# A change to a kernel

A Trainium2 kernel in Tile. Each change is traced through the code before it is run; then its result is given, and at the end why.

## The inputs

From the reference program:

~~~python
D_MODEL = 1024
BATCH = 1
SEQ = 256
DEPTH = 2
N_A = DEPTH // 2
N_B = DEPTH - N_A
CONV_W = 3
N_HEADS = 16
HEAD_DIM = D_MODEL // N_HEADS
ATT_DIM = N_HEADS * HEAD_DIM
MOBA_BLOCK = 256
MOBA_TOP_K = 3
Q_CHUNK = 128
N_BUCKETS = 32
MAX_EXACT = N_BUCKETS // 2
REL_MAX_DIST = 128
D_FF = 2816
FFN_CONV_W = 3
EPS = 1e-6
NEG = -1e30
kernel_name = "yoco_shortconv_moba_convglu"
_drawn_inputs = setup_inputs
def setup_inputs(seed: int = 0) -> dict:
    key = jax.random.key(seed)
    ks = jax.random.split(key, 20)
    f32 = jnp.float32
    nrm = lambda k, shape, sc: (jax.random.normal(k, shape, f32) * sc)
    gain = lambda k, shape: 1.0 + 0.05 * jax.random.normal(k, shape, f32)
    return {
        "x": jax.random.normal(ks[0], (BATCH, SEQ, D_MODEL), f32),
        "a_norm": gain(ks[1], (N_A, D_MODEL)),
        "a_w_in": nrm(ks[2], (N_A, D_MODEL, 3 * D_MODEL), D_MODEL ** -0.5),
        "a_conv": nrm(ks[3], (N_A, CONV_W, D_MODEL), CONV_W ** -0.5),
        "a_w_out": nrm(ks[4], (N_A, D_MODEL, D_MODEL), D_MODEL ** -0.5),
        "kv_norm": gain(ks[5], (D_MODEL,)),
        "w_k": nrm(ks[6], (D_MODEL, ATT_DIM), D_MODEL ** -0.5),
        "w_v": nrm(ks[7], (D_MODEL, ATT_DIM), D_MODEL ** -0.5),
        "b_norm": gain(ks[8], (N_B, D_MODEL)),
        "b_w_q": nrm(ks[9], (N_B, D_MODEL, ATT_DIM), D_MODEL ** -0.5),
        "b_w_o": nrm(ks[10], (N_B, ATT_DIM, D_MODEL), ATT_DIM ** -0.5),
        "rel_bias": nrm(ks[11], (N_BUCKETS, N_HEADS), 0.5),
        "f_norm": gain(ks[12], (DEPTH, D_MODEL)),
        "f_w_up": nrm(ks[13], (DEPTH, D_MODEL, 2 * D_FF), D_MODEL ** -0.5),
        "f_conv": nrm(ks[14], (DEPTH, FFN_CONV_W, 2 * D_FF), FFN_CONV_W ** -0.5),
        "f_conv_b": nrm(ks[15], (DEPTH, 2 * D_FF), 0.02),
        "f_w_down": nrm(ks[16], (DEPTH, D_FF, D_MODEL), D_FF ** -0.5),
        "final_norm": gain(ks[17], (D_MODEL,)),
    }
def setup_inputs(seed=0):
    import zlib
    import numpy as np
    out = dict(_drawn_inputs(seed))
    spreads = {}
    factors = {'kv_norm': 5.23, 'b_norm': 8.0, 'f_conv_b': 3.465}
    for name, (base, spread) in spreads.items():
        noise = np.random.default_rng([zlib.crc32(name.encode()), seed]).standard_normal(out[name].shape)
        drawn = base * np.exp(spread * noise) if base else spread * noise
        out[name] = __import__('jax').numpy.asarray(drawn.astype(out[name].dtype))
    for name, factor in factors.items():
        out[name] = (out[name] * factor).astype(out[name].dtype)
    return out
~~~

## The kernel

This version passes the check below. Lines that stand in the diff are not repeated here, as marked.

~~~python
import math
from contextlib import ExitStack
import numpy as np
import concourse.bass as bass
import concourse.tile as tile
from concourse import mybir
from concourse._compat import with_exitstack
from concourse.masks import make_identity
F32 = mybir.dt.float32
F32R = mybir.dt.float32r
I32 = mybir.dt.int32
AF = mybir.ActivationFunctionType
OP = mybir.AluOpType
S = 256
D = 1024
KT = D // 128
NH = 16
FF = 2816
FJ = FF // 128
EPS = 1e-6
NEG = -1e30
N_BUCKETS = 32
MAX_EXACT = 16
REL_MAX_DIST = 128
BIG = 2 * KT * 128
# ... lines 26 to 31 stand in the diff
def yoco_kernel(ctx: ExitStack, tc: tile.TileContext, t: dict, out: bass.AP):
# ... lines 33 to 140 stand in the diff
    ones = const.tile([128, 128], F32, name="ones")
    G.memset(ones, 1.0)
    def par(c, k=0):
        return pk[:, c + k:c + k + 1]
    def mm3(o, wh, wl, xh, xl, start, stop):
        PE.matmul(o, wh, xh, start=start, stop=False, skip_group_check=True)
# ... lines 147 to 198 stand in the diff
            PE.matmul(ps[:, c:c + 1], sq[:, 2, c * 128:(c + 1) * 128], ones[:, 0:1],
                      start=(c == 0), stop=True, skip_group_check=True)
# ... lines 201 to 220 stand in the diff
    ext_d = dram.tile([NH, 384], F32, name="ext_d")
# ... lines 222 to 360 stand in the diff
                PE.matmul(o, xvh[:, k, tok], wh[:, k, 0, :], start=(k == 0 and c == 0), stop=False,
                          skip_group_check=True)
# ... lines 363 to 507 stand in the diff
                         / np.float32(math.log(REL_MAX_DIST / MAX_EXACT))
                         * np.float32(N_BUCKETS - MAX_EXACT)).astype(np.int32)
    return np.where(n < MAX_EXACT, n, np.minimum(large, N_BUCKETS - 1))
def _hot():
    b = _buckets()
    h = np.zeros((33, 384), np.float32)
    for i in range(384):
        d = min(i - 127, S - 1)
        h[b[d] if d >= 0 else 32, i] = -1.0
    return h
def _lay_out(i):
    a = {k: np.asarray(v) for k, v in i.items()}
    c = np.ascontiguousarray
    kpc = lambda w: w.reshape(KT, 128, -1)
    cols = lambda v: v.reshape(-1, 128).T
    r = {}
    r["xT"] = c(a["x"][0].T.reshape(KT, 128, S).transpose(1, 0, 2))
    win = kpc(a["a_w_in"][0]).reshape(KT, 128, 3, KT, 128)
    r["w_mc"] = c(win[:, :, 1:3].transpose(3, 1, 0, 2, 4)).reshape(KT, 128, BIG)
    r["w_mb"] = c(win[:, :, 0].transpose(2, 1, 0, 3)).reshape(KT, 128, SMALL)
    r["w_mo"] = c(a["a_w_out"][0].reshape(KT, 128, D))
    up = a["f_w_up"].reshape(2, KT, 128, 2, FJ, 128)
    r["w_up"] = c(up.transpose(0, 4, 2, 1, 3, 5)).reshape(2, FJ, 128, BIG)
    r["w_dn"] = c(a["f_w_down"].reshape(2, FJ, 128, D))
    r["w_v"] = c(kpc(a["w_v"]).reshape(KT, 128, 4, 256).transpose(2, 1, 0, 3)).reshape(4, 128, BIG)
    qk = np.stack([kpc(a["b_w_q"][0]).reshape(KT, 128, KT, 128), kpc(a["w_k"]).reshape(KT, 128, KT, 128)], 3)
    r["w_qk"] = c(qk.transpose(2, 1, 0, 3, 4)).reshape(KT, 128, BIG)
    r["w_o"] = c(a["b_w_o"][0].reshape(KT, 128, D))
    r["pk"] = c(np.concatenate([
        cols(a["a_norm"][0]), cols(a["kv_norm"]), cols(a["b_norm"][0]),
        cols(a["f_norm"].reshape(-1)), cols(a["final_norm"]),
# ... lines 539 to 544 stand in the diff
def kernel(**inputs):
    import concourse.bacc as _bacc
    from concourse.bass_utils import run_bass_kernel_spmd as _run
    arrays = _lay_out(inputs)
# ... lines 549 to 557 stand in the diff
~~~

## The check

Each version is built for the chip and then run in the instruction-level simulator with its race detector on. The run must end, and the outputs must be finite and agree with the reference within bounds. A version can fail by a data race, a semaphore race, a deadlock, NaN or inf, wrong values, a read of memory that it has not written, or a refusal by the build. The simulator fills memory that was never written with NaN and refuses most reads of bytes that still belong to an earlier tile. Tile gives a tile its slot at its first write; tiles of one tag take their slots in the order in which the code first writes them, while other ready work may be reordered; a deadlock over slots is found when the kernel is built.

## Change 1, to the kernel above

~~~diff
--- before.py
+++ after.py
@@ -26,6 +26,7 @@
 SMALL = KT * 128
 P_AN, P_KVN, P_BN, P_FN, P_FIN, P_CONV, P_FCW, P_FCB = 0, 8, 16, 24, 40, 48, 72, 336
 P_ALL = 424
+OUT_SHAPE = (S, D)
 def f32(ap):
     return ap.bitcast(F32)
 @with_exitstack
@@ -33,108 +34,87 @@
     nc = tc.nc
     V, A, G, PE = nc.vector, nc.scalar, nc.gpsimd, nc.tensor
     const = ctx.enter_context(tc.tile_pool(name="const", bufs=1))
-    wpool = ctx.enter_context(tc.tile_pool(name="wpool", bufs=3))
+    wpool = ctx.enter_context(tc.tile_pool(name="wpool", bufs=1))
     act = ctx.enter_context(tc.tile_pool(name="act", bufs=2))
     tmp = ctx.enter_context(tc.tile_pool(name="tmp", bufs=2))
     dram = ctx.enter_context(tc.tile_pool(name="dram", bufs=1, space=bass.MemoryType.DRAM))
     psum = ctx.enter_context(tc.tile_pool(name="psum", bufs=1, space=bass.MemoryType.PSUM))
     ctx.enter_context(tc.manual_schedule())
-    units = []
+    RAW_BUFS = {"B": 3, "S": 2}
+    by_tag = {"B": [], "S": []}
+    ptr = {"B": [0, 0], "S": [0, 0]}
     class Unit:
-        def __init__(self, src, n):
+        def __init__(self, src, n, slots=(0, 1, 2)):
             self.src, self.n, self.tag = src, n, "B" if n == BIG else "S"
             self.raw = self.hi = self.lo = None
             self.used = False
-            self.at = sum(u.tag == self.tag for u in units)
-            units.append(self)
-        def load(self, parts=1):
-            self.raw = wpool.tile([128, self.n], F32, name="raw" + self.tag, bufs=3)
-            for q in range(parts):
-                c = slice(q * self.n // parts, (q + 1) * self.n // parts)
-                nc.sync.dma_start(self.raw[:, c], self.src[:, c])
-        def split_hi(self, parts=1):
-            self.hi = wpool.tile([128, self.n], F32R, name="hi" + self.tag, bufs=HI_BUFS[self.tag])
-            for q in range(parts):
-                c = slice(q * self.n // parts, (q + 1) * self.n // parts)
-                A.activation(self.hi[:, c], self.raw[:, c], AF.Copy)
-        def split_lo(self, parts=1):
-            self.lo = wpool.tile([128, self.n], F32R, name="lo" + self.tag, bufs=LO_BUFS[self.tag])
-            for q in range(parts):
-                c = slice(q * self.n // parts, (q + 1) * self.n // parts)
-                V.tensor_sub(self.lo[:, c], self.raw[:, c], f32(self.hi[:, c]))
+            mine = by_tag[self.tag]
+            self.at = len(mine)
+            last = {s: max([u.at for u in mine if u.slot == s], default=-1) for s in slots}
+            self.slot = min(slots, key=lambda s: (last[s], s))
+            self.prev = mine[last[self.slot]] if last[self.slot] >= 0 else None
+            mine.append(self)
+        def load(self, part=0, parts=1):
+            if self.raw is None:
+                self.raw = wpool.tile([128, self.n], F32, name="raw" + self.tag, bufs=RAW_BUFS[self.tag])
+            c = slice(part * self.n // parts, (part + 1) * self.n // parts)
+            nc.sync.dma_start(self.raw[:, c], self.src[:, c])
+        def split_hi(self, part=0, parts=1):
+            if self.hi is None:
+                self.hi = wpool.tile([128, self.n], F32R, name=f"hi{self.tag}{self.slot}")
+            c = slice(part * self.n // parts, (part + 1) * self.n // parts)
+            A.activation(self.hi[:, c], self.raw[:, c], AF.Copy)
+        def split_lo(self, part=0, parts=1):
+            if self.lo is None:
+                self.lo = wpool.tile([128, self.n], F32R, name=f"lo{self.tag}{self.slot}")
+            c = slice(part * self.n // parts, (part + 1) * self.n // parts)
+            V.tensor_sub(self.lo[:, c], self.raw[:, c], f32(self.hi[:, c]))
         def v(self, part, m):
             return part.rearrange("p (a m c) -> p a m c", m=m, c=self.n // (m * KT))
-    HI_BUFS = {"B": 2, "S": 2}
-    LO_BUFS = {"B": 2, "S": 2}
-    MC = [None] * KT
-    MB = [None] * KT
-    MO = [None] * KT
-    UP = [[None] * FJ for _ in range(2)]
-    DN = [[None] * FJ for _ in range(2)]
+    def hi(tag, parts=1):
+        n = ptr[tag][0]
+        if n < len(by_tag[tag]) and (by_tag[tag][n].prev is None or by_tag[tag][n].prev.used):
+            for q in range(parts):
+                by_tag[tag][n].split_hi(q, parts)
+            ptr[tag][0] += 1
+    def lo(tag, parts=1):
+        n = ptr[tag][1]
+        if n < ptr[tag][0]:
+            for q in range(parts):
+                by_tag[tag][n].split_lo(q, parts)
+            ptr[tag][1] += 1
+            if n + RAW_BUFS[tag] < len(by_tag[tag]):
+                by_tag[tag][n + RAW_BUFS[tag]].load()
+    MC = [Unit(t["w_mc"][j], BIG) for j in range(KT)]
+    MB, MO = [], []
     for j in range(KT):
-        MC[j] = Unit(t["w_mc"][j], BIG)
-        MB[j] = Unit(t["w_mb"][j], SMALL)
-        if j >= 1:
-            MO[j - 1] = Unit(t["w_mo"][j - 1], SMALL)
-    MO[KT - 1] = Unit(t["w_mo"][KT - 1], SMALL)
-    def ffn_units(layer):
-        for i in range(FJ + 2):
-            if i < FJ:
-                UP[layer][i] = Unit(t["w_up"][layer, i], BIG)
-            if i >= 2:
-                DN[layer][i - 2] = Unit(t["w_dn"][layer, i - 2], SMALL)
-    ffn_units(0)
-    WV = [Unit(t["w_v"][n], BIG) for n in range(4)]
-    QK = [Unit(t["w_qk"][j], BIG) for j in range(KT)]
+        MB.append(Unit(t["w_mb"][j], SMALL))
+        if j >= 2:
+            MO.append(Unit(t["w_mo"][j - 2], SMALL))
+    MO += [Unit(t["w_mo"][j], SMALL) for j in (KT - 2, KT - 1)]
+    UP, DN = [None, None], [None, None]
+    UP[0] = [Unit(t["w_up"][0, i], BIG) for i in range(FJ)]
+    DN[0] = [Unit(t["w_dn"][0, i], SMALL) for i in range(FJ)]
+    heads = [("v", 0), ("v", 1), ("v", 2)] + [("q", j) for j in range(KT)] + [("v", 3)]
+    WH = {k: Unit(t["w_v" if k[0] == "v" else "w_qk"][k[1]], BIG, (0, 1)) for k in heads}
     WO = [Unit(t["w_o"][j], SMALL) for j in range(KT)]
-    ffn_units(1)
-    by_tag = {g: [u for u in units if u.tag == g] for g in "BS"}
-    micro = []
-    for n, u in enumerate(units):
-        if n == 0:
-            micro.append((u, "hi"))
-        if n + 1 < len(units):
-            micro.append((units[n + 1], "hi"))
-        micro.append((u, "lo"))
-    state = {"m": 0}
-    def allowed():
-        u, what = micro[state["m"]]
-        bufs = (HI_BUFS if what == "hi" else LO_BUFS)[u.tag]
-        return u.at < bufs or by_tag[u.tag][u.at - bufs].used
-    def advance():
-        u, what = micro[state["m"]]
-        state["m"] += 1
-        parts = 4 if u is units[0] else 1
-        if what == "hi":
-            u.split_hi(parts)
-        else:
-            u.split_lo(parts)
-            if u.at + 3 < len(by_tag[u.tag]):
-                by_tag[u.tag][u.at + 3].load()
-    def fill(k=1):
-        while k and state["m"] < len(micro) and allowed():
-            advance()
-            k -= 1
-    def need(u):
-        while u.lo is None:
-            assert allowed()
-            advance()
+    UP[1] = [Unit(t["w_up"][1, i], BIG, (0, 1) if i < 2 else (0, 1, 2)) for i in range(FJ)]
+    DN[1] = [Unit(t["w_dn"][1, i], SMALL) for i in range(FJ)]
     xT = act.tile([128, KT, S], F32, name="xres", bufs=1)
     pk = const.tile([128, P_ALL], F32, name="pk")
     nc.scalar.dma_start(pk[:, :P_FCW], t["pk"][:, :P_FCW])
-    u0 = units[0]
-    u0.raw = wpool.tile([128, BIG], F32, name="rawB", bufs=3)
     for q in range(4):
         nc.sync.dma_start(xT[:, 2 * q:2 * q + 2, :], t["xT"][:, 2 * q:2 * q + 2, :])
-        c = slice(q * BIG // 4, (q + 1) * BIG // 4)
-        nc.sync.dma_start(u0.raw[:, c], u0.src[:, c])
-    first = [u for u in units if u.at < 3 and u is not u0]
-    for u in first:
-        u.load()
+        MC[0].load(q, 4)
+        MB[0].load(q, 4)
+    for q in range(4):
+        MC[1].load(q, 4)
+    MB[1].load()
+    MC[2].load()
     nc.scalar.dma_start(pk[:, P_FCW:], t["pk"][:, P_FCW:])
-    rb = const.tile([33, NH], F32, name="rb")
+    rb = tmp.tile([33, NH], F32, name="rb", bufs=1)
     nc.scalar.dma_start(rb, t["rb"])
-    hot = const.tile([33, 384], F32, name="hot")
+    hot = tmp.tile([33, 384], F32, name="hot", tag="sc", bufs=3)
     nc.scalar.dma_start(hot, t["hot"])
     ident = const.tile([128, 128], F32, name="ident")
     make_identity(nc, ident)
@@ -147,52 +127,79 @@
         PE.matmul(o, wh, xl, start=False, stop=False, skip_group_check=True)
         PE.matmul(o, wl, xh, start=False, stop=stop, skip_group_check=True)
     def up_step(u, o, xh, xl, m, ks=range(KT)):
-        need(u)
+        assert u.lo is not None
         wh, wl = u.v(u.hi, m), u.v(u.lo, m)
         for k in ks:
             for i in range(m):
                 mm3(o[:, i, :], wh[:, k, i, :], wl[:, k, i, :], xh[:, k, :], xl[:, k, :],
                     start=(k == 0 and i == 0), stop=(k == KT - 1))
-        if ks[-1] == KT - 1:
+        u.used = ks[-1] == KT - 1
+    def down_bank(u, b, acc, hh, hl, first, last):
+        for m in (2 * b, 2 * b + 1):
+            mm3(acc[b][:, m % 2, :], u.hi[:, m * 128:(m + 1) * 128], u.lo[:, m * 128:(m + 1) * 128],
+                hh, hl, start=(first and m % 2 == 0), stop=last)
+    def token_bank(u, b, acc, hh, hl, first, last):
+        tok, f = slice(b // 2 * 128, b // 2 * 128 + 128), slice(b % 2 * 512, b % 2 * 512 + 512)
+        o = acc[b].rearrange("p a s -> p (a s)")
+        PE.matmul(o, hh[:, tok], u.hi[:, f], start=first, stop=False, skip_group_check=True)
+        PE.matmul(o, hh[:, tok], u.lo[:, f], start=False, stop=False, skip_group_check=True)
+        PE.matmul(o, hl[:, tok], u.hi[:, f], start=False, stop=last, skip_group_check=True)
+    def down_step(u, acc, h, first=False, bank=down_bank):
+        assert u.lo is not None
+        for b in range(4):
+            bank(u, b, acc, *h, first, False)
+        u.used = True
+    def down_last(u2, acc, h2, bank=down_bank):
+        for b in range(4):
+            for n in range(2):
+                assert u2[n].lo is not None
+                bank(u2[n], b, acc, *h2[n], False, n == 1)
+        for u in u2:
             u.used = True
-    def down_step(u, acc, hh, hl, first, last):
-        need(u)
-        for m in range(KT):
-            mm3(acc[m // 2][:, m % 2, :], u.hi[:, m * 128:(m + 1) * 128], u.lo[:, m * 128:(m + 1) * 128],
-                hh, hl, start=(first and m % 2 == 0), stop=last)
-        u.used = True
-    def acc_banks():
-        return [psum.tile([128, 2, S], F32, name="acc", bufs=4) for _ in range(4)]
+    def acc_bank():
+        return psum.tile([128, 2, S], F32, name="acc", bufs=4)
     def up_bank():
         return psum.tile([128, 2, S], F32, name="up", bufs=3)
-    def scaled(x, gain, k, xh, xl):
-        A.activation(xh[:, k, :], x[:, k, :], AF.Identity, scale=par(gain, k))
-        V.scalar_tensor_tensor(xl[:, k, :], x[:, k, :], par(gain, k), f32(xh[:, k, :]),
-                               op0=OP.mult, op1=OP.subtract)
     def rev(a):
         return a[..., ::-1]
+    def same(a):
+        return a
     def parts_tiles():
         return (act.tile([128, KT, S], F32R, name="xh", tag="xh"), act.tile([128, KT, S], F32R, name="xl", tag="xl"))
-    def boundary(acc, xo, gain, order=lambda a: a):
-        xn = xo
-        xh, xl = parts_tiles()
-        for q in range(4):
-            if acc is not None:
-                V.tensor_add(xn[:, 2 * q:2 * q + 2, :], acc[q], xo[:, 2 * q:2 * q + 2, :])
-            for k in (2 * q, 2 * q + 1):
-                A.activation(xh[:, k, :], order(xn[:, k, :]), AF.Identity, scale=par(gain, k))
-            for k in (2 * q, 2 * q + 1):
-                V.scalar_tensor_tensor(xl[:, k, :], order(xn[:, k, :]), par(gain, k), f32(xh[:, k, :]),
-                                       op0=OP.mult, op1=OP.subtract)
-        return xn, xh, xl
-    def square_sum(xn, order=lambda a: a):
-        sq = act.tile([128, KT, S], F32, name="sq", tag="oh", bufs=1)
-        for q in range(4):
-            A.activation(sq[:, 2 * q:2 * q + 2, :], xn[:, 2 * q:2 * q + 2, :], AF.Square)
+    def scaled_hi(x, gain, ks, xh, order=same):
+        for k in ks:
+            A.activation(xh[:, k, :], order(x[:, k, :]), AF.Identity, scale=par(gain, k))
+    def scaled_lo(x, gain, ks, xh, xl, order=same):
+        for k in ks:
+            V.scalar_tensor_tensor(xl[:, k, :], order(x[:, k, :]), par(gain, k), f32(xh[:, k, :]),
+                                   op0=OP.mult, op1=OP.subtract)
+    def squares(x, sq, q):
+        A.activation(sq[:, 2 * q:2 * q + 2, :], x[:, 2 * q:2 * q + 2, :], AF.Square)
+    def sum_squares(sq, order=same):
         V.tensor_add(sq[:, 0:4, :], sq[:, 0:4, :], sq[:, 4:8, :])
         V.tensor_add(sq[:, 0:2, :], sq[:, 0:2, :], sq[:, 2:4, :])
         V.tensor_add(sq[:, 2, :], order(sq[:, 0, :]), order(sq[:, 1, :]))
-        return sq
+    def square_tile():
+        return act.tile([128, KT, S], F32, name="sq", tag="oh", bufs=1)
+    def boundary(acc, x, gain, order=same):
+        xh, xl = parts_tiles()
+        sq = square_tile()
+        for q in range(5):
+            if q < 4:
+                V.tensor_add(x[:, 2 * q:2 * q + 2, :], acc[q], x[:, 2 * q:2 * q + 2, :])
+                scaled_hi(x, gain, (2 * q, 2 * q + 1), xh, order)
+            if q:
+                scaled_lo(x, gain, (2 * q - 2, 2 * q - 1), xh, xl, order)
+                squares(x, sq, q - 1)
+        lo("B")
+        sum_squares(sq, order)
+        return xh, xl, sq
+    def rsqrt(ms, y, a):
+        V.tensor_scalar(y.bitcast(I32), ms.bitcast(I32), -0.5, float(0x5F3759DF), op0=OP.mult, op1=OP.add)
+        for _ in range(3):
+            V.tensor_mul(a, y, y)
+            V.scalar_tensor_tensor(a, a, -0.5, ms, op0=OP.mult, op1=OP.mult)
+            V.scalar_tensor_tensor(y, a, 1.5, y, op0=OP.add, op1=OP.mult)
     def rstd_cols(sq):
         ps = psum.tile([128, 512], F32, name="misc", bufs=1)
         for c in range(2):
@@ -201,20 +208,15 @@
         w = tmp.tile([128, 8], F32, name="nw")
         ms, y, a = w[:, 0:2], w[:, 2:4], w[:, 4:6]
         V.tensor_scalar(ms, ps[:, 0:2], 1.0 / D, EPS, op0=OP.mult, op1=OP.add)
-        V.tensor_scalar(y.bitcast(I32), ms.bitcast(I32), -0.5, float(0x5F3759DF), op0=OP.mult, op1=OP.add)
-        for _ in range(4):
-            V.tensor_mul(a, y, y)
-            V.tensor_mul(a, a, ms)
-            V.tensor_scalar(a, a, -0.5, 1.5, op0=OP.mult, op1=OP.add)
-            V.tensor_mul(y, y, a)
-        dg = tmp.tile([128, 2, 128], F32, name="dg", bufs=1)
+        rsqrt(ms, y, a)
+        dg = tmp.tile([128, 2, 128], F32, name="dg", tag="bias")
         for c in range(2):
             V.tensor_scalar(dg[:, c, :], ident, y[:, c:c + 1], None, op0=OP.mult)
         return y, dg
-    def rstd_rows(dg, scales, orders=(lambda a: a,)):
+    def rstd_rows(dg, scales=(1.0,), orders=(same,)):
         ps = psum.tile([128, 512], F32, name="misc", bufs=1)
         PE.matmul(ps[:, :S], ones, dg.rearrange("p c s -> p (c s)"), start=True, stop=True)
-        r = act.tile([128, len(scales), S], F32, name="rr")
+        r = act.tile([128, 2, S], F32, name="rr", bufs=1)
         for n, s in enumerate(scales):
             A.activation(r[:, n, :], orders[n](ps[:, :S]), AF.Copy, scale=s)
         return r
@@ -222,139 +224,189 @@
     def bias_table():
         ps = psum.tile([128, 512], F32, name="misc", bufs=1)
         PE.matmul(ps[:NH, :384], rb, hot, start=True, stop=True)
-        e = tmp.tile([NH, 384], F32, name="ext", bufs=1)
-        V.tensor_copy(e, ps[:NH, :384])
-        nc.sync.dma_start(ext_d, e)
+        e = tmp.tile([NH, 384], F32, name="ext", tag="pr", bufs=4)
+        A.activation(e, ps[:NH, :384], AF.Copy)
+        nc.scalar.dma_start(ext_d, e)
     def bias_pair(j):
-        b = tmp.tile([128, 2, S], F32, name="bias", bufs=2)
+        b = tmp.tile([128, 2, S], F32, name="bias", tag="bias")
         nc.sync.dma_start(b, bass.AP(tensor=ext_d.tensor, offset=ext_d.offset + 2 * j * 384,
                                      ap=[[1, 128], [384, 2], [1, S]]))
         return b
-    def conv_tail(o, u, w):
-        V.scalar_tensor_tensor(o[:, 1:], u[:, :S - 1], w(1), o[:, 1:], op0=OP.mult, op1=OP.add)
-        V.scalar_tensor_tensor(o[:, 2:], u[:, :S - 2], w(0), o[:, 2:], op0=OP.mult, op1=OP.add)
-    def split_act(src, tag, shape, bufs=3):
+    def split_act(src, tag, shape, bufs):
         h = tmp.tile(shape, F32R, name="sh", tag=tag + "h", bufs=bufs)
-        lo = tmp.tile(shape, F32R, name="sl", tag=tag + "l", bufs=bufs)
-        A.activation(h, src, AF.Copy)
-        fill(1)
-        V.tensor_sub(lo, src, f32(h))
-        return h, lo
-    _, xh, xl = boundary(None, xT, P_AN)
-    sq = square_sum(xT)
+        lw = tmp.tile(shape, F32R, name="sl", tag=tag + "l", bufs=bufs)
+        return (h, lw), lambda: A.activation(h, src, AF.Copy), lambda: V.tensor_sub(lw, src, f32(h))
+    def tap(o, u, w, back):
+        V.scalar_tensor_tensor(o[:, back:], u[:, :S - back], w, o[:, back:], op0=OP.mult, op1=OP.add)
     mc, mb, z = {}, {}, {}
+    xh, xl = parts_tiles()
+    mc[0], mb[0] = up_bank(), acc_bank()
+    for q in range(4):
+        scaled_hi(xT, P_AN, (2 * q, 2 * q + 1), xh)
+        scaled_lo(xT, P_AN, (2 * q, 2 * q + 1), xh, xl)
+        for u in (MC[0], MB[0]):
+            u.split_hi(q, 4)
+            u.split_lo(q, 4)
+        up_step(MC[0], mc[0], xh, xl, 2, (2 * q, 2 * q + 1))
+        up_step(MB[0], mb[0], xh, xl, 1, (2 * q, 2 * q + 1))
+    ptr["B"], ptr["S"] = [1, 1], [1, 1]
+    by_tag["S"][RAW_BUFS["S"]].load()
+    by_tag["B"][RAW_BUFS["B"]].load()
+    hi("B", 4)
+    lo("B", 4)
+    sq = square_tile()
+    for q in range(4):
+        squares(xT, sq, q)
+    hi("S")
+    sum_squares(sq)
+    lo("S")
     rr = None
     def mixer_a(j):
-        w = lambda n: par(P_CONV, 3 * j + n)
+        w = [par(P_CONV, 3 * j + n) for n in range(3)]
         m = tmp.tile([128, 2, S], F32, name="u", bufs=2)
         V.tensor_mul(m[:, 1, :], mc[j][:, 0, :], rr[:, 1, :])
         V.tensor_mul(m[:, 0, :], mc[j][:, 1, :], m[:, 1, :])
         o = tmp.tile([128, 2, S], F32, name="cv", bufs=2)
-        A.activation(o[:, 0, :], m[:, 0, :], AF.Identity, scale=w(2))
-        fill(1)
-        conv_tail(o[:, 0, :], m[:, 0, :], w)
+        A.activation(o[:, 0, :], m[:, 0, :], AF.Identity, scale=w[2])
+        hi("B")
+        lo("S")
+        tap(o[:, 0, :], m[:, 0, :], w[1], 1)
+        tap(o[:, 0, :], m[:, 0, :], w[0], 2)
         V.tensor_mul(o[:, 1, :], o[:, 0, :], rr[:, 0, :])
-        return o
+        return o[:, 1, :]
     def mixer_b(j, o):
         hid = tmp.tile([128, S], F32, name="hid", tag="pr", bufs=4)
-        V.tensor_mul(hid, mb[j][:, 0, :], o[:, 1, :])
-        z[j] = split_act(hid, "z", [128, S])
+        V.tensor_mul(hid, mb[j][:, 0, :], o)
+        z[j], zh, zl = split_act(hid, "z", [128, S], 4)
+        zh()
+        if j < KT - 1:
+            lo("B")
+        zl()
     acc = None
-    for j in range(KT):
-        if j >= 2:
-            o = mixer_a(j - 1)
-            mixer_b(j - 1, o)
+    for j in range(1, KT):
         mc[j] = up_bank()
+        if j == 1:
+            up_step(MC[1], mc[1], xh, xl, 2, range(0, 4))
+            _, dg = rstd_cols(sq)
+            hi("B")
+            lo("B")
+            up_step(MC[1], mc[1], xh, xl, 2, range(4, 8))
+            mb[1] = acc_bank()
+            up_step(MB[1], mb[1], xh, xl, 1, range(0, 4))
+            rps = psum.tile([128, 512], F32, name="misc", bufs=1)
+            PE.matmul(rps[:, :S], ones, dg.rearrange("p c s -> p (c s)"), start=True, stop=True)
+            rr = act.tile([128, 2, S], F32, name="rr", bufs=1)
+            A.activation(rr[:, 0, :], rps[:, :S], AF.Copy)
+            hi("S")
+            A.activation(rr[:, 1, :], rr[:, 0, :], AF.Square)
+            up_step(MB[1], mb[1], xh, xl, 1, range(4, 8))
+            lo("S")
+            mixer_b(0, mixer_a(0))
+            hi("S")
+            mixer_b(1, mixer_a(1))
+            for _ in range(2):
+                hi("S")
+                lo("S")
+            continue
         up_step(MC[j], mc[j], xh, xl, 2)
-        fill(2)
-        if j == 0:
-            ycol, dg = rstd_cols(sq)
+        o = mixer_a(j)
         mb[j] = up_bank()
         up_step(MB[j], mb[j], xh, xl, 1)
-        fill(2)
-        if j == 0:
-            rps = psum.tile([128, 512], F32, name="misc", bufs=1)
-            PE.matmul(rps[:, :S], ones, dg.rearrange("p c s -> p (c s)"), start=True, stop=True)
-            rr = act.tile([128, 2, S], F32, name="rr")
-            A.activation(rr[:, 0, :], rps[:, :S], AF.Copy)
-            V.tensor_mul(rr[:, 1, :], rr[:, 0, :], rr[:, 0, :])
-            o = mixer_a(0)
-            mixer_b(0, o)
+        if j == 2:
             bias_table()
-        if j >= 1:
-            if j == 1:
-                acc = acc_banks()
-            if j == KT - 1:
-                o = mixer_a(j)
-                mixer_b(j, o)
-            down_step(MO[j - 1], acc, *z[j - 1], first=(j == 1), last=False)
-            fill(2)
-    down_step(MO[KT - 1], acc, *z[KT - 1], first=False, last=True)
-    x1, xh, xl = boundary(acc, xT, P_FN)
-    def ffn(layer, x, xh, xl):
-        ub, hd = {}, {}
-        st = {}
-        def chain(j):
-            cw = lambda half, n: par(P_FCW, 3 * (2 * FJ * layer + half * FJ + j) + n)
+            acc = [acc_bank() for _ in range(4)]
+        mixer_b(j, o)
+        hi("S")
+        lo("S")
+        down_step(MO[j - 2], acc, z[j - 2], first=(j == 2))
+        hi("S")
+        if j == KT - 1:
+            lo("S")
+    down_last(MO[KT - 2:], acc, [z[KT - 2], z[KT - 1]])
+    xh, xl, sq = boundary(acc, xT, P_FN)
+    hi("S")
+    lo("S")
+    LAG = 3
+    def ffn(layer, xh, xl, sq, bank=down_bank, between=None):
+        ub, hd, low = {}, {}, {}
+        up, dn = UP[layer], DN[layer]
+        def conv(j):
+            c0 = 2 * FJ * layer + j
+            cw = [[par(P_FCW, 3 * (c0 + half * FJ) + n) for n in range(3)] for half in range(2)]
             u = tmp.tile([128, 2, S], F32, name="u", bufs=2)
-            V.tensor_mul(u, ub[j], st["rr"].to_broadcast([128, 2, S]))
+            V.tensor_mul(u, ub[j], rr[:, 0:1, :].to_broadcast([128, 2, S]))
+            if j:
+                low[j - 1]()
             o = tmp.tile([128, 2, S], F32, name="cv", bufs=2)
             for half in range(2):
-                A.activation(o[:, half, :], u[:, half, :], AF.Identity, scale=cw(half, 2),
-                             bias=par(P_FCB, 2 * FJ * layer + half * FJ + j))
-            fill(1)
-            for half in range(2):
-                conv_tail(o[:, half, :], u[:, half, :], lambda n: cw(half, n))
+                A.activation(o[:, half, :], u[:, half, :], AF.Identity, scale=cw[half][2],
+                             bias=par(P_FCB, c0 + half * FJ))
+            for back in (1, 2):
+                for half in range(2):
+                    tap(o[:, half, :], u[:, half, :], cw[half][2 - back], back)
+            return o
+        def gate(j, o, last=False):
             sl = tmp.tile([128, S], F32, name="sl", tag="sc", bufs=3)
+            if last:
+                hi("S")
             A.activation(sl, o[:, 0, :], AF.Silu)
-            fill(1)
+            if not last:
+                hi("S")
+                lo("B")
             hid = tmp.tile([128, S], F32, name="hid", tag="pr", bufs=4)
             V.tensor_mul(hid, sl, o[:, 1, :])
-            hd[j] = split_act(hid, "z", [128, S])
+            hd[j], zh, low[j] = split_act(hid, "z", [128, S], 4)
+            zh()
+            lo("S")
+            if last:
+                low[j]()
         acc = None
-        sq = square_sum(x)
-        for i in range(FJ + 2):
-            if 2 <= i <= FJ:
-                chain(i - 1)
-            if i < FJ:
-                ub[i] = up_bank()
-                if i == 1:
-                    up_step(UP[layer][i], ub[i], xh, xl, 2, range(0, 4))
-                    _, dg = rstd_cols(sq)
-                    up_step(UP[layer][i], ub[i], xh, xl, 2, range(4, 8))
-                    st["rr"] = rstd_rows(dg, [1.0])
-                    chain(0)
-                else:
-                    up_step(UP[layer][i], ub[i], xh, xl, 2)
-                fill(2)
-            if i >= 2:
-                if i == 2:
-                    acc = acc_banks()
-                down_step(DN[layer][i - 2], acc, *hd[i - 2], first=(i == 2), last=(i == FJ + 1))
-                fill(2)
+        for i in range(FJ):
+            ub[i] = up_bank()
+            if i == 1:
+                up_step(up[1], ub[1], xh, xl, 2, range(0, 2))
+                _, dg = rstd_cols(sq)
+                up_step(up[1], ub[1], xh, xl, 2, range(2, 7))
+                rr = rstd_rows(dg)
+                up_step(up[1], ub[1], xh, xl, 2, range(7, 8))
+                gate(0, conv(0))
+                hi("B")
+            else:
+                up_step(up[i], ub[i], xh, xl, 2)
+            last = i == FJ - 1
+            if i:
+                o = conv(i)
+                if not last:
+                    gate(i, o)
+            if i == 0 and between:
+                between()
+            if i >= LAG:
+                if i == LAG:
+                    acc = [acc_bank() for _ in range(4)]
+                down_step(dn[i - LAG], acc, hd[i - LAG], first=(i == LAG), bank=bank)
+            if last:
+                gate(i, o, True)
+            elif i == FJ - 2:
+                hi("S")
+                lo("S")
+            hi("B")
+        down_step(dn[FJ - 3], acc, hd[FJ - 3], bank=bank)
+        down_last(dn[FJ - 2:], acc, [hd[FJ - 2], hd[FJ - 1]], bank)
         return acc
-    acc = ffn(0, x1, xh, xl)
-    x2, xvh, xvl = boundary(acc, x1, P_KVN, rev)
-    sq = square_sum(x2, rev)
+    acc = ffn(0, xh, xl, sq)
+    xvh, xvl, sq = boundary(acc, xT, P_KVN, rev)
     xqh, xql = parts_tiles()
-    vh = act.tile([128, 2, D], F32R, name="vh", bufs=1)
-    vl = act.tile([128, 2, D], F32R, name="vl", bufs=1)
-    vb = {}
+    vh = wpool.tile([128, 2, D], F32R, name="vh", tag="hiB2")
+    vl = wpool.tile([128, 2, D], F32R, name="vl", tag="loB2")
+    oh = None
+    ol = act.tile([128, KT, S], F32R, name="ol", tag="ol", bufs=1)
+    vb, qb, qs, sb, pr, pt, ps_, ob, bias = {}, {}, {}, {}, {}, {}, {}, {}, {}
     ycol = rr = None
-    def v_out(n):
-        for c in range(2):
-            cols = slice(n * 256, (n + 1) * 256)
-            A.activation(vh[:, c, cols], vb[n][:, c, :], AF.Identity, scale=ycol[:, c:c + 1])
-            V.scalar_tensor_tensor(vl[:, c, cols], vb[n][:, c, :], ycol[:, c:c + 1], f32(vh[:, c, cols]),
-                                   op0=OP.mult, op1=OP.subtract)
-    for n in range(4):
-        if n >= 2:
-            v_out(n - 1)
-        vb[n] = up_bank()
-        u = WV[n]
-        need(u)
+    def v_step(n, ks=range(KT)):
+        u = WH["v", n]
+        assert u.lo is not None
         wh, wl = u.v(u.hi, 1), u.v(u.lo, 1)
-        for k in range(KT):
+        for k in ks:
             for c in range(2):
                 tok = slice(c * 128, (c + 1) * 128)
                 o = vb[n][:, c, :]
@@ -363,145 +415,215 @@
                 PE.matmul(o, xvh[:, k, tok], wl[:, k, 0, :], start=False, stop=False, skip_group_check=True)
                 PE.matmul(o, xvl[:, k, tok], wh[:, k, 0, :], start=False, stop=(k == KT - 1),
                           skip_group_check=True)
-            if n == 1 and k == 3:
-                ycol, dg = rstd_cols(sq)
-        u.used = True
-        for k in (2 * n, 2 * n + 1):
-            scaled(x2, P_BN, k, xqh, xql)
-        if n == 1:
-            rr = rstd_rows(dg, [-0.125, 1.0], [rev, lambda a: a])
-            v_out(0)
-        fill(2)
-    oh = act.tile([128, KT, S], F32R, name="oh", tag="oh", bufs=1)
-    ol = act.tile([128, KT, S], F32R, name="ol", bufs=1)
-    qb, qs, sb, pr, pt, ps_, ob, bias = {}, {}, {}, {}, {}, {}, {}, {}
+        u.used = ks[-1] == KT - 1
+    def v_out(n):
+        cols = slice(n * 256, (n + 1) * 256)
+        for c in range(2):
+            A.activation(vh[:, c, cols], vb[n][:, c, :], AF.Identity, scale=ycol[:, c:c + 1])
+        for c in range(2):
+            V.scalar_tensor_tensor(vl[:, c, cols], vb[n][:, c, :], ycol[:, c:c + 1], f32(vh[:, c, cols]),
+                                   op0=OP.mult, op1=OP.subtract)
+    def qk_step(j, ks=range(KT)):
+        u = WH["q", j]
+        assert u.lo is not None
+        wh, wl = u.v(u.hi, 2), u.v(u.lo, 2)
+        for k in ks:
+            mm3(qb[j][:, 0, :], wh[:, k, 0, :], wl[:, k, 0, :], xqh[:, k, :], xql[:, k, :],
+                start=(k == 0), stop=(k == KT - 1))
+            mm3(qb[j][:, 1, :], wh[:, k, 1, :], wl[:, k, 1, :], xvh[:, k, :], xvl[:, k, :],
+                start=False, stop=(k == KT - 1))
+        u.used = ks[-1] == KT - 1
     def qk_out(j):
         q = tmp.tile([128, 2, S], F32, name="u", bufs=2)
         V.tensor_mul(q, qb[j], rr)
-        qs[j] = split_act(q, "q", [128, 2, S], 2)
+        h = tmp.tile([128, 2, S], F32R, name="qh", tag="cv", bufs=2)
+        lw = tmp.tile([128, 2, S], F32R, name="ql", tag="ql", bufs=2)
+        A.activation(h, q, AF.Copy)
+        qs[j] = h, lw
+        return lambda: V.tensor_sub(lw, q, f32(h))
     def scores(j, bank):
-        h, lo = qs[j]
-        for e in range(2):
-            b = sb[j, e] = bank()
-            b = b.rearrange("p a s -> p (a s)")
+        h, lw = qs[j]
+        for e in range(2):
+            sb[j, e] = bank()
+            b = sb[j, e].rearrange("p a s -> p (a s)")
             d = slice(e * 64, (e + 1) * 64)
             for c, o in ((1, b[:, 0:256]), (0, b[:, 256:384])):
                 tok, ks = slice(c * 128, (c + 1) * 128), slice(128 - c * 128, S)
                 PE.matmul(o, h[d, 0, tok], h[d, 1, ks], start=(c == 1), stop=False, skip_group_check=True)
-                PE.matmul(o, h[d, 0, tok], lo[d, 1, ks], start=False, stop=False, skip_group_check=True)
-                PE.matmul(o, lo[d, 0, tok], h[d, 1, ks], start=False, stop=True, skip_group_check=True)
+                PE.matmul(o, h[d, 0, tok], lw[d, 1, ks], start=False, stop=False, skip_group_check=True)
+                PE.matmul(o, lw[d, 0, tok], h[d, 1, ks], start=False, stop=True, skip_group_check=True)
+    CHUNKS = ((0, slice(0, 256), slice(0, 256)), (1, slice(256, 384), slice(0, 128)))
     def softmax(j):
         sc, st = {}, {}
         for e in range(2):
             b = sb[j, e].rearrange("p a s -> p (a s)")
             sc[e] = tmp.tile([128, 384], F32, name="sc", tag="sc", bufs=3)
             st[e] = tmp.tile([128, 8], F32, name="st", bufs=4)
-            for n, cols, bc in ((0, slice(0, 256), slice(0, 256)), (1, slice(256, 384), slice(0, 128))):
+            for n, cols, bc in CHUNKS:
                 V.tensor_tensor_reduce(sc[e][:, cols], b[:, cols], bias[j][:, e, bc], 1.0, 3.0e38,
                                        OP.add, OP.min, st[e][:, n:n + 1])
         for e in range(2):
             pr[j, e] = tmp.tile([128, 384], F32, name="pr", tag="pr", bufs=4)
-            for n, cols in ((0, slice(0, 256)), (1, slice(256, 384))):
+            for n, cols, _ in CHUNKS:
                 A.activation(pr[j, e][:, cols], sc[e][:, cols], AF.Exp, scale=-1.0, bias=st[e][:, n:n + 1],
                              accum_out=st[e][:, 2 + n:3 + n])
-        fill(1)
-        for e in range(2):
-            V.reciprocal(st[e][:, 4:6], st[e][:, 2:4])
-            for n, cols in ((0, slice(0, 256)), (1, slice(256, 384))):
-                V.tensor_scalar(pr[j, e][:, cols], pr[j, e][:, cols], st[e][:, 4 + n:5 + n], None, op0=OP.mult)
+        def finish():
+            for e in range(2):
+                V.reciprocal(st[e][:, 4:6], st[e][:, 2:4])
+                for n, cols, _ in CHUNKS:
+                    A.activation(pr[j, e][:, cols], pr[j, e][:, cols], AF.Identity, scale=st[e][:, 4 + n:5 + n])
+        return finish
     def transposes(j, bank):
         for e in range(2):
-            b = pt[j, e] = bank()
-            b = b.rearrange("p a s -> p (a s)")
+            pt[j, e] = bank()
+            b = pt[j, e].rearrange("p a s -> p (a s)")
             p = pr[j, e]
             PE.transpose(b[:, 0:128], p[:, 256:384], ident)
             PE.transpose(b[:, 128:256], p[:, 128:256], ident)
             PE.transpose(b[:, 256:384], p[:, 0:128], ident)
     def pt_out(j):
+        low = []
         for e in range(2):
             b = pt[j, e].rearrange("p a s -> p (a s)")[:, 0:384]
-            ps_[j, e] = split_act(b, "z", [128, 384])
+            ps_[j, e], make_hi, make_lo = split_act(b, "z", [128, 384], 4)
+            make_hi()
+            low.append(make_lo)
+        return lambda: [f() for f in low]
     def pv(j, bank):
         b = ob[j] = bank()
         f = slice(j * 128, (j + 1) * 128)
         for e in range(2):
-            h, lo = ps_[j, e]
-            mm3(b[:, e, :], vh[:, 1, f], vl[:, 1, f], h[:, 0:256], lo[:, 0:256], start=(e == 0), stop=False)
-            mm3(b[:, e, 128:256], vh[:, 0, f], vl[:, 0, f], h[:, 256:384], lo[:, 256:384], start=False, stop=True)
+            h, lw = ps_[j, e]
+            mm3(b[:, e, :], vh[:, 1, f], vl[:, 1, f], h[:, 0:256], lw[:, 0:256], start=(e == 0), stop=False)
+            mm3(b[:, e, 128:256], vh[:, 0, f], vl[:, 0, f], h[:, 256:384], lw[:, 256:384], start=False, stop=True)
     def o_out(j):
         for e in range(2):
             d = slice(e * 64, (e + 1) * 64)
             A.activation(oh[d, j, :], ob[j][d, e, :], AF.Copy)
+        for e in range(2):
+            d = slice(e * 64, (e + 1) * 64)
             V.tensor_sub(ol[d, j, :], ob[j][d, e, :], f32(oh[d, j, :]))
-    acc_bank = lambda: psum.tile([128, 2, S], F32, name="acc", bufs=4)
-    bias[0] = bias_pair(0)
-    for i in range(KT + 1):
-        if i == 0:
-            v_out(3)
-        if i >= 1:
-            qk_out(i - 1)
-        if i >= 2:
-            softmax(i - 2)
-        if i >= 3:
-            pt_out(i - 3)
-        if i >= 4:
-            o_out(i - 4)
-        if i < KT:
-            if i + 1 < KT:
-                bias[i + 1] = bias_pair(i + 1)
-            qb[i] = up_bank()
-            u = QK[i]
-            need(u)
-            wh, wl = u.v(u.hi, 2), u.v(u.lo, 2)
-            for k in range(KT):
-                mm3(qb[i][:, 0, :], wh[:, k, 0, :], wl[:, k, 0, :], xqh[:, k, :], xql[:, k, :],
-                    start=(k == 0), stop=(k == KT - 1))
-                mm3(qb[i][:, 1, :], wh[:, k, 1, :], wl[:, k, 1, :], xvh[:, k, :], xvl[:, k, :],
-                    start=False, stop=(k == KT - 1))
-            u.used = True
-            fill(2)
-            if i >= 2:
-                transposes(i - 2, acc_bank)
-            if i >= 1:
-                scores(i - 1, acc_bank)
-            if i >= 3:
-                pv(i - 3, up_bank)
+    class Held:
+        used = False
+    next(u for u in UP[1] if u.slot == 2).prev = Held
+    low_q, low_p, fin = {}, {}, {}
+    def attend(i, qk=True, s=True, tr=True, v=True, banks=(acc_bank, acc_bank, up_bank)):
+        if tr and 0 <= i - 2 < KT:
+            transposes(i - 2, banks[0])
+        if s and 0 <= i - 1 < KT:
+            scores(i - 1, banks[1])
+        if v and 0 <= i - 3 < KT:
+            pv(i - 3, banks[2])
+        if qk:
+            hi("B")
+        if qk and i < KT:
+            low_q[i] = qk_out(i)
+        if tr and 0 <= i - 2 < KT:
+            low_p[i - 2] = pt_out(i - 2)
+        if s and 0 <= i - 1 < KT:
+            fin[i - 1] = softmax(i - 1)
+        if qk:
+            lo("B")
+        if tr and 0 <= i - 2 < KT:
+            low_p[i - 2]()
+        if qk and i < KT:
+            low_q[i]()
+        if v and 0 <= i - 3 < KT:
+            o_out(i - 3)
+        if s and 0 <= i - 1 < KT:
+            fin[i - 1]()
+    for kind, n in heads:
+        if kind == "v":
+            vb[n] = acc_bank() if n < 3 else up_bank()
+            if n == 1:
+                v_step(1, range(0, 4))
+                ycol, dg = rstd_cols(sq)
+                v_step(1, range(4, 8))
+                oh = act.tile([128, KT, S], F32R, name="oh", tag="oh", bufs=1)
+            elif n == 2:
+                v_step(2, range(0, 2))
+                rr = rstd_rows(dg, (-0.125, 1.0), (rev, same))
+                v_step(2, range(2, 8))
+                bias[0] = bias_pair(0)
+            else:
+                v_step(n)
+            if n == 0:
+                scaled_hi(xT, P_BN, range(0, 6), xqh)
+                hi("B")
+                scaled_hi(xT, P_BN, range(6, 8), xqh)
+                lo("B")
+            elif n == 1:
+                scaled_lo(xT, P_BN, range(0, 4), xqh, xql)
+                hi("B")
+                lo("B")
+                scaled_lo(xT, P_BN, range(4, 8), xqh, xql)
+                v_out(0)
+            elif n == 2:
+                hi("B")
+                v_out(1)
+                lo("B")
+                v_out(2)
+            else:
+                v_out(3)
+                hi("B")
+                lo("B")
         else:
-            scores(KT - 1, acc_bank)
-            transposes(KT - 2, up_bank)
-            pv(KT - 3, up_bank)
-    softmax(KT - 1)
-    pt_out(KT - 2)
-    o_out(KT - 3)
+            qb[n] = up_bank()
+            qk_step(n)
+            attend(n)
+            if n + 1 < KT:
+                bias[n + 1] = bias_pair(n + 1)
+            if n < 3:
+                hi("S")
+                lo("S")
+    attend(KT)
     def wo(j):
-        down_step(WO[j], acc, oh[:, j, :], ol[:, j, :], first=(j == 0), last=(j == KT - 1))
-        fill(2)
-    acc = acc_banks()
+        down_step(WO[j], acc, (oh[:, j, :], ol[:, j, :]), first=(j == 0))
+        if j < 5:
+            hi("S")
+            lo("S")
+    acc = [acc_bank() for _ in range(4)]
     wo(0)
     wo(1)
-    transposes(KT - 1, up_bank)
-    pv(KT - 2, up_bank)
-    pt_out(KT - 1)
+    attend(KT + 1, banks=(up_bank, None, up_bank))
     wo(2)
     wo(3)
-    pv(KT - 1, up_bank)
-    o_out(KT - 2)
-    o_out(KT - 1)
-    for j in range(4, KT):
-        wo(j)
-    x3, xh, xl = boundary(acc, x2, P_FN + KT)
-    acc = ffn(1, x3, xh, xl)
-    x4 = x3
-    for q in range(4):
-        V.tensor_add(x4[:, 2 * q:2 * q + 2, :], acc[q], x3[:, 2 * q:2 * q + 2, :])
-    sq = square_sum(x4)
-    _, dg = rstd_cols(sq)
-    rr = rstd_rows(dg, [1.0])
-    y = act.tile([128, KT, S], F32, name="y", tag="xh")
-    for k in range(KT):
-        V.scalar_tensor_tensor(y[:, k, :], x4[:, k, :], par(P_FIN, k), rr[:, 0, :], op0=OP.mult, op1=OP.mult)
-        if k % 2:
-            nc.sync.dma_start(out[:, k - 1:k + 1, :], y[:, k - 1:k + 1, :])
+    attend(KT + 2, banks=(None, None, up_bank))
+    Held.used = True
+    wo(4)
+    wo(5)
+    down_last(WO[KT - 2:], acc, [(oh[:, j, :], ol[:, j, :]) for j in (KT - 2, KT - 1)])
+    xh, xl, sq = boundary(acc, xT, P_FN + KT)
+    hi("B")
+    lo("B")
+    hi("S")
+    lo("S")
+    xt = act.tile([128, 4, 512], F32, name="xt", tag="ol", bufs=1)
+    gb = act.tile([128, D], F32, name="gb", tag="xl")
+    y = act.tile([128, 4, 512], F32, name="y", tag="xh")
+    nc.sync.dma_start(gb, t["gf"].to_broadcast([128, D]))
+    def turn():
+        for b in range(4):
+            ps = acc_bank().rearrange("p a s -> p (a s)")
+            for m in range(4):
+                k = b % 2 * 4 + m
+                PE.transpose(ps[:, m * 128:(m + 1) * 128], xT[:, k, b // 2 * 128:b // 2 * 128 + 128], ident)
+            A.activation(xt[:, b, :], ps, AF.Copy)
+    acc = ffn(1, xh, xl, sq, token_bank, turn)
+    for c in range(2):
+        w = tmp.tile([128, 8], F32, name="nw")
+        for h in range(2):
+            b = 2 * c + h
+            V.tensor_add(xt[:, b, :], acc[b].rearrange("p a s -> p (a s)"), xt[:, b, :])
+            A.activation(y[:, b, :], xt[:, b, :], AF.Square, accum_out=w[:, h:h + 1])
+        V.tensor_add(w[:, 2:3], w[:, 0:1], w[:, 1:2])
+        V.tensor_scalar(w[:, 2:3], w[:, 2:3], 1.0 / D, EPS, op0=OP.mult, op1=OP.add)
+        rsqrt(w[:, 2:3], w[:, 3:4], w[:, 4:5])
+        for h in range(2):
+            b = 2 * c + h
+            V.scalar_tensor_tensor(y[:, b, :], xt[:, b, :], w[:, 3:4], gb[:, h * 512:(h + 1) * 512],
+                                   op0=OP.mult, op1=OP.mult)
+            (nc.sync, nc.scalar)[h].dma_start(out[c * 128:(c + 1) * 128, h * 512:(h + 1) * 512], y[:, b, :])
 def _buckets():
     n = np.arange(S)
     large = MAX_EXACT + (np.log(np.maximum(n, 1).astype(np.float32) / np.float32(MAX_EXACT))
@@ -539,6 +661,7 @@
         a["a_conv"][0].reshape(3, KT, 128).transpose(2, 1, 0).reshape(128, -1),
         a["f_conv"].reshape(2, 3, 2 * FJ, 128).transpose(3, 0, 2, 1).reshape(128, -1),
         a["f_conv_b"].reshape(4 * FJ, 128).T], 1))
+    r["gf"] = c(a["final_norm"].reshape(1, D))
     r["rb"] = c(np.concatenate([a["rel_bias"], np.full((1, NH), NEG, np.float32)], 0))
     r["hot"] = _hot()
     return r
@@ -549,9 +672,8 @@
     nc = _bacc.Bacc("TRN2", target_bir_lowering=False, num_devices=1)
     t = {n: nc.dram_tensor(n, v.shape, mybir.dt.from_np(v.dtype), kind="ExternalInput").ap()
          for n, v in arrays.items()}
-    out = nc.dram_tensor("out", (128, KT, S), F32, kind="ExternalOutput").ap()
+    out = nc.dram_tensor("out", OUT_SHAPE, F32, kind="ExternalOutput").ap()
     with tile.TileContext(nc) as tc:
         yoco_kernel(tc, t, out)
     r = _run(nc, [arrays], core_ids=[0])
-    y = np.asarray(r.results[0]["out"])
-    return np.ascontiguousarray(y.transpose(2, 1, 0).reshape(1, S, D))
+    return np.asarray(r.results[0]["out"]).reshape(1, S, D)
~~~

### Trace

1. Hunks in order.
 - `OUT_SHAPE` is added.
 - `wpool` is now bufs=1: three raw B slots, two raw S, and separate tags `hiB0..2`, `loB0..2`, `hiS0..2`, `loS0..2`.
 - The `units`/`need`/`fill` queue becomes `ptr`, `hi`, `lo` and asserts.
 - `rb`, `hot`, `dg` and `ext` move into shared tmp tags.
 - Helpers change: `down_bank`, `token_bank`, `boundary`, and `rsqrt` with three rounds.
 - `ext_d` is written from the scalar queue.
 - Mixer, FFN (LAG 3) and attention (`attend`) are reordered. `vh`/`vl` live in tags `hiB2`/`loB2`, guarded by `Held`.
 - The tail computes token-major output using `xt`, `gb`, `y`. `gf` is added and `out` is (256, 1024).

2. Space, in bytes per partition.
 - wpool: 3·8192 + 2·4096 + 6·8192 + 6·4096 = 106496.
 - act: xres 8192, xh 16384, xl 16384, oh 8192, rr 2048, ol 8192, in all 59392.
 - tmp: rb 64, sc 4608, pr 6144, nw 64, bias 4096, u 4096, cv 4096, zh 6144, zl 6144, ql 4096, st 128, in all 39680.
 - const: 1696 + 512 + 512 = 2720.
 - The total is 208288. The Trainium skill's SBUF page gives about 208 KiB usable, so about 4,500 bytes remain.
 - PSUM: acc 4, up 3, misc 1 make eight banks.

3. Slots. B indices: MC 0..7 and UP0 8..29 cycle modulo 3. Heads 30..41 alternate slots 0 and 1. UP1[0] = 42 takes slot 0, UP1[1] = 43 takes slot 1. UP1[2] = 44 has last uses {42, 43, 29} and takes slot 2, so it is the unit that `next(u for u in UP[1] if u.slot == 2).prev = Held` finds. S: MB0, MB1, MB2, MO0, MB3, MO1 ... MO7 are 0..15, DN0 16..37, WO 38..45, DN1 46..67.

4. Can an `assert u.lo is not None` fire in the mixer? Writing [hi, lo] counts: after column 0 both are [1,1]; before j=1 both are [2,2]. During j=1 B reaches [5,5]. S reaches [5,5] and stops at MO1, whose prev MB2 is unused.
 - j=2: MC2 and MB2 are used; B 6, S passes MO1; `down_step` takes MO0 (3); S ends [7,6].
 - j=3: `lo("S")` in `mixer_a` gives 7, then 8; MO1 (5) is ready; S ends [9,8].
 - j=5: B hi is 9, S ends [13,12].
 - j=7: MB7 (12) and MO5 (13) are ready, MO6 and MO7 (14, 15) are split, and DN0[0] makes S [17,17].
 No assert fires.

5. Raw slots: `if n + RAW_BUFS[tag] < len(by_tag[tag])` loads n+2 or n+3 only after `split_lo` of n, the last reader of that raw slot. The two hand-written loads after column 0 replace the ones that the skipped `lo` for unit 0 would have issued. No unit is split before its load, since hi leads lo by at most one.

6. Mixer banks: up allocations run mc0, mc1, mc2, mb2, mc3, mb3. mb2 reuses mc0's bank, read by `mixer_a(0)` in j=1; mb3 reuses mc2's, read in `mixer_a(2)`. mb0 and mb1 take acc banks, read by `mixer_b(0)` and `mixer_b(1)` before `acc = [acc_bank() ...]` at j=2. No later-written reader blocks a reuse.

7. FFN layer 0 enters with B [11,11], S [18,18].
 - i=0: hi gives [12,11].
 - i=1: gate(0) makes S 19 and B lo 12; after the end, B is 13.
 - i=2: [14,13].
 - i=3: UP0[3] (11) is ready; DN0[0] (16) runs.
 - i=4: S 20, B ends [16,15].
 - Steady: B ends trip i at [12+i, 11+i], S at 16+i, while the down unit is 13+i.
 - i=20: the extra pair takes S to 37 and B is [32,31].
 - i=21: DN0[18] (34) is used before `gate(i, o, True)`, whose `hi("S")` brings in 37. `down_last` has 36 and 37.

8. Is a low half of hidden used before it is written? `low[j]` runs in `conv(j+1)`. `down_step` for j waits until i = j+3, and `if last: low[j]()` covers 21. Four z slots suffice: hd[i] reuses hd[i-4], consumed at trip i-1. Does an accumulation start wrongly? `start=(first and m % 2 == 0)` starts each bank once. The odd half finds clear bits and overwrites, which the Trainium skill's PSUM page describes; `down_last` closes both halves.

9. Heads. `boundary` gives B [32,32]. v0 uses 30, then v2 is split; v1 uses 31, then q0; v2 uses 32, then q1. q0 to q7 each bring in the unit two ahead. q7 brings UP1[0], v3 brings UP1[1]: [44,44]. Every later `hi("B")` up to attend(10) meets `Held.used = False`.
 `vh` and `vl` first appear in `v_out(0)`, after UP0[21]'s last `up_step`. pv(6) and pv(7) need columns 768 up, from `v_out(3)`. pv(5) runs in attend(8) with columns 640..767 from `v_out(2)`, and pv(6) only in attend(9). `Held.used = True` follows attend(10), the last pv, so UP1[2] overwrites `vh` only after every reader.

10. Shared small tags in attention.
 - bias: dg, bias0, bias1, bias2 alternate; `bias[n + 1]` is written after attend(n), in which softmax(n-1) read the old slot.
 - qs: scores(i-1) precedes `qk_out(i)`.
 - zh/zl hold two heads for two j.
 - acc: vb0..2, sb0 pair, pt0 pair, sb1 pair. Each reused bank has been evacuated in the previous attend.
 - oh's first write in attend(3) follows sq's last read in `rstd_cols`.
 - `ycol` lives in an nw slot not reused before `v_out(3)`.
 `ext_d` is written by scalar-queue DMA and read from sync; both name the same tile tensor, on which Tile puts the wait. The handle's tracking is not printed, but the address expression is unchanged.

11. Output projection: S has WO0..2; wo(0)..wo(4) each add one, giving WO7 (45) by wo(4). wo(2) to wo(5) read oh columns already written, and column 7 comes from attend(10) before `down_last`. Then UP1[2] and DN1[0] are split: [45,45], [47,47]. Layer 1 has one S unit fewer, but gate(0) and gate(1) add 47 and 48, reaching 49 where layer 0 had 19 relative to 16. The cadence then matches.

12. Tail. `turn` transposes xT[:, k, tok] with k = b%2·4+m into xt[:, b, m·128..], so rows are tokens of half b//2 and columns start at b%2·512. `token_bank` uses the same slices; its 512 fp32 columns fit one bank. Its four temporary acc banks are copied out before acc is taken at i=3. `xt` follows ol's last read in `down_last`; `gb` and `y` take `xl` and `xh` slots whose attention tiles were last read in the heads loop. `rsqrt` computes y·(1.5 − 0.5·ms·y²); three rounds from a few percent error reach fp32 level. Each `tensor_add` has just one PSUM input. The DMA to `out[c * 128:(c + 1) * 128, h * 512:(h + 1) * 512]` matches (256, 1024), and the final reshape needs no transpose.

13. Weighing: no step leaves a fault open. The riskiest new access is `vh`/`vl` in weight slot 2, closed by `Held.used = True` after attend(10). Remaining doubt lies in the space margin and the DRAM round trip. The forecast is a pass.

Verdict before the run: it passes the check (chance of passing: 83 in 100).

### Result

The version passed the check.

## Why change 1 passed

A near version deadlocked:

~~~text
DeadlockException: Deadlock detected!
Tile rawB_4663 (needed by I-4664, InstDMACopy from kernel.py::61) is waiting for a slot of tag 'rawB' (without tag= or offset=, a tile's tag is its name) of pool 'wpool' (bufs=3); all of that tag's slots are held by rawB_4269, rawB_4403, rawB_4533.
Tile hiB2_4659 (needed by I-4660, InstActivation from kernel.py::66) is waiting for a slot of tag 'hiB2' (without tag= or offset=, a tile's tag is its name) of pool 'wpool' (bufs=1); all of that tag's slots are held by vh_3573.
If the tiles on a line above must be live at the same time, raise bufs= for their tag or give some of them another tag.
  line 644, in kernel: with tile.TileContext(nc) as tc:
~~~

From that version to this one (the hunks that bear on the fault; 12 others are left out):

~~~diff
--- before.py
+++ after.py
@@ -96,9 +96,8 @@
     UP[0] = [Unit(t["w_up"][0, i], BIG) for i in range(FJ)]
     DN[0] = [Unit(t["w_dn"][0, i], SMALL) for i in range(FJ)]
-    heads = [("v", 0), ("v", 1), ("q", 0), ("q", 1), ("v", 2), ("q", 2), ("q", 3), ("v", 3),
-             ("q", 4), ("q", 5), ("q", 6), ("q", 7)]
+    heads = [("v", 0), ("v", 1), ("v", 2)] + [("q", j) for j in range(KT)] + [("v", 3)]
     WH = {k: Unit(t["w_v" if k[0] == "v" else "w_qk"][k[1]], BIG, (0, 1)) for k in heads}
     WO = [Unit(t["w_o"][j], SMALL) for j in range(KT)]
-    UP[1] = [Unit(t["w_up"][1, i], BIG) for i in range(FJ)]
+    UP[1] = [Unit(t["w_up"][1, i], BIG, (0, 1) if i < 2 else (0, 1, 2)) for i in range(FJ)]
     DN[1] = [Unit(t["w_dn"][1, i], SMALL) for i in range(FJ)]
     xT = act.tile([128, KT, S], F32, name="xres", bufs=1)
@@ -486,4 +504,7 @@
             d = slice(e * 64, (e + 1) * 64)
             V.tensor_sub(ol[d, j, :], ob[j][d, e, :], f32(oh[d, j, :]))
+    class Held:
+        used = False
+    next(u for u in UP[1] if u.slot == 2).prev = Held
     low_q, low_p, fin = {}, {}, {}
     def attend(i, qk=True, s=True, tr=True, v=True, banks=(acc_bank, acc_bank, up_bank)):
@@ -494,4 +515,6 @@
         if v and 0 <= i - 3 < KT:
             pv(i - 3, banks[2])
+        if qk:
+            hi("B")
         if qk and i < KT:
             low_q[i] = qk_out(i)
@@ -500,56 +523,64 @@
         if s and 0 <= i - 1 < KT:
             fin[i - 1] = softmax(i - 1)
+        if qk:
+            lo("B")
         if tr and 0 <= i - 2 < KT:
             low_p[i - 2]()
         if qk and i < KT:
             low_q[i]()
+        if v and 0 <= i - 3 < KT:
+            o_out(i - 3)
         if s and 0 <= i - 1 < KT:
             fin[i - 1]()
-        if v and 0 <= i - 3 < KT:
-            o_out(i - 3)
     for kind, n in heads:
         if kind == "v":
-            vb[n] = acc_bank() if n < 2 else up_bank()
-            v_step(n)
+            vb[n] = acc_bank() if n < 3 else up_bank()
+            if n == 1:
+                v_step(1, range(0, 4))
+                ycol, dg = rstd_cols(sq)
+                v_step(1, range(4, 8))
+                oh = act.tile([128, KT, S], F32R, name="oh", tag="oh", bufs=1)
+            elif n == 2:
+                v_step(2, range(0, 2))
+                rr = rstd_rows(dg, (-0.125, 1.0), (rev, same))
+                v_step(2, range(2, 8))
+                bias[0] = bias_pair(0)
+            else:
+                v_step(n)
             if n == 0:
-                scaled(xT, P_BN, range(0, 4), xqh, xql)
+                scaled_hi(xT, P_BN, range(0, 6), xqh)
+                hi("B")
+                scaled_hi(xT, P_BN, range(6, 8), xqh)
+                lo("B")
+            elif n == 1:
+                scaled_lo(xT, P_BN, range(0, 4), xqh, xql)
                 hi("B")
                 lo("B")
-                scaled(xT, P_BN, range(4, 8), xqh, xql)
-                bias[0] = bias_pair(0)
-            elif n == 1:
+                scaled_lo(xT, P_BN, range(4, 8), xqh, xql)
+                v_out(0)
+            elif n == 2:
+                hi("B")
+                v_out(1)
+                lo("B")
+                v_out(2)
+            else:
+                v_out(3)
                 hi("B")
                 lo("B")
-            else:
-                hi("S")
-                hi("B")
-                lo("S")
-                lo("B")
-                v_out(n)
         else:
             qb[n] = up_bank()
-            if n == 0:
-                qk_step(0, range(0, 4))
-                ycol, dg = rstd_cols(sq)
-                qk_step(0, range(4, 8))
-                rr = rstd_rows(dg, (-0.125, 1.0), (same, rev))
-                v_out(0)
-                v_out(1)
-            else:
-                qk_step(n)
+            qk_step(n)
+            attend(n)
             if n + 1 < KT:
                 bias[n + 1] = bias_pair(n + 1)
-            attend(n)
-            if n == 0:
+            if n < 3:
                 hi("S")
-            hi("B")
-            lo("B")
-            if n == 0:
                 lo("S")
-    attend(KT, banks=(acc_bank, acc_bank, up_bank))
+    attend(KT)
     def wo(j):
         down_step(WO[j], acc, (oh[:, j, :], ol[:, j, :]), first=(j == 0))
-        hi("S")
-        lo("S")
+        if j < 5:
+            hi("S")
+            lo("S")
     acc = [acc_bank() for _ in range(4)]
     wo(0)
@@ -559,12 +590,13 @@
     wo(3)
     attend(KT + 2, banks=(None, None, up_bank))
+    Held.used = True
     wo(4)
     wo(5)
-    hi("B")
-    lo("B")
     down_last(WO[KT - 2:], acc, [(oh[:, j, :], ol[:, j, :]) for j in (KT - 2, KT - 1)])
     xh, xl, sq = boundary(acc, xT, P_FN + KT)
     hi("B")
     lo("B")
+    hi("S")
+    lo("S")
     xt = act.tile([128, 4, 512], F32, name="xt", tag="ol", bufs=1)
     gb = act.tile([128, D], F32, name="gb", tag="xl")
~~~

The riskiest place is `vh`/`vl`, which occupy the single-slot tags `hiB2` and `loB2` while weights keep streaming. `hi` admits a unit only if `prev` is None or `prev.used`, and that flag knows nothing of `vh`.

In the near version `UP[1]` could take any slot. The heads used slots 0 and 1, so UP1[0] (index 42) took slot 2 and its `prev` was UP0[21], used long before. `hi("B")` could therefore emit a write of `hiB2` while `pv` reads of `vh` still lay ahead. The message matches: `hiB2_4659`, needed by an InstActivation, waits for the slot held by `vh_3573`. Likely that write stood in ScalarE order before the `pt_out` work that the last `pv` needs. The full `rawB` tag fits loads queued behind the stalled splits.

Here `(0, 1) if i < 2` sends UP1[0] and UP1[1] to slots 0 and 1, so UP1[2] (44) is the first in slot 2. Its `prev` is `Held`, and `Held.used = True` stands after `attend(KT + 2`, which issues pv(7). `hi("B")` therefore stops at 44 until then.

The deciding rule comes from the code and the message: under `manual_schedule`, a write to a one-slot tag must not stand ahead, in its engine's order, of work that the last reader of the tile it replaces needs.

On a chip. No chip run of this version is shown, and a pass in the simulator leaves that open.

The trace in hindsight. The forecast was right. Step 9 decided it, with the slots from step 3: UP1[2] is held until after attend(10). The recounts of space (208288, leaving about 4,500) and of the `[hi, lo]` counts agree.

Step 10 is false where it says "Each reused bank has been evacuated in the previous attend". The second sb0 bank and the pt0 pair reuse vb0, vb1 and vb2, which `v_out(0)`, `v_out(1)` and `v_out(2)` empty in the heads loop. Only the later reuses fit the sentence. Step 1 is also wrong about `rb`: it moves into `tmp` under a tag of its own with `bufs=1`, as the 64 bytes in step 2 count it, and only `hot`, `dg` and `ext` take shared tags.

The pass settles step 13's doubts over space and the DRAM round trip for the build and simulator. The tracking behind `ext_d` in step 10 rested on an unprinted builder detail.

To carry over. When a long-lived tile borrows a slot from a rotating weight tag, check that the admission test for the next unit in that slot waits for the last reader of the borrowed tile, and not only for the previous weight.
